# A change to a kernel

A Trainium2 kernel in raw Bass. Each change is traced through the code before it is run; then its result is given, and at the end why.

## The inputs

From the reference program:

~~~python
D_MODEL = 1024
BATCH = 1
SEQ = 512
DEPTH = 2
CTX_LEN = 256
GRID_W = 64
MIX_WIDTH = D_MODEL
RET_HEADS = 4
RET_WIDTH = MIX_WIDTH // 4
RET_DV = RET_WIDTH // RET_HEADS
RET_DK = RET_DV // 2
GLA_HEADS = 4
GLA_WIDTH = MIX_WIDTH // 4
GLA_DV = GLA_WIDTH // GLA_HEADS
GLA_DK = GLA_DV // 2
GLA_RANK = 16
GLA_TAU = 16.0
GQA_WIDTH = MIX_WIDTH - RET_WIDTH - GLA_WIDTH
GQA_HEAD_DIM = 64
GQA_HEADS = GQA_WIDTH // GQA_HEAD_DIM
GQA_KV_HEADS = 2
GQA_GROUP = GQA_HEADS // GQA_KV_HEADS
D_FF = 4 * D_MODEL
SCAN_CHUNK = 64
Q_BLOCK = 128
ROPE_BASE = 10000.0
NORM_EPS = 1e-6
IN_SPLIT_SIZES = (RET_HEADS * RET_DK, RET_HEADS * RET_DK, RET_WIDTH, RET_WIDTH,
                  GLA_HEADS * GLA_DK, GLA_HEADS * GLA_DK, GLA_WIDTH, GLA_WIDTH, 2 * GLA_RANK,
                  GQA_WIDTH, GQA_KV_HEADS * GQA_HEAD_DIM, GQA_KV_HEADS * GQA_HEAD_DIM)
IN_WIDTH = sum(IN_SPLIT_SIZES)
kernel_name = 'hybrid_ret_gla_gqa_prefix_dit_block'
_drawn_inputs = setup_inputs
def setup_inputs(seed: int = 0) -> dict:
    key = jax.random.key(seed)
    ks = jax.random.split(key, 20)
    nrm = lambda k, shape, s: jax.random.normal(k, shape, jnp.float32) * s
    ret_logit0 = jnp.asarray(np.log(2.0 ** (5.0 + np.arange(RET_HEADS)) - 1.0), dtype=jnp.float32)
    return {
        'x': nrm(ks[0], (BATCH, SEQ, D_MODEL), 1.0),
        'c': nrm(ks[1], (BATCH, D_MODEL), 1.0),
        'ctx': nrm(ks[2], (BATCH, CTX_LEN, D_MODEL), 1.0),
        'c_ctx': nrm(ks[3], (D_MODEL,), 1.0),
        'mod_w': nrm(ks[4], (DEPTH, D_MODEL, 6 * D_MODEL), 0.5 * D_MODEL ** -0.5),
        'mod_b': nrm(ks[5], (DEPTH, 6 * D_MODEL), 0.01),
        'attn_norm_g': 1.0 + nrm(ks[6], (DEPTH, D_MODEL), 0.05),
        'mlp_norm_g': 1.0 + nrm(ks[7], (DEPTH, D_MODEL), 0.05),
        'w_in': nrm(ks[8], (DEPTH, D_MODEL, IN_WIDTH), D_MODEL ** -0.5),
        'w_out': nrm(ks[9], (DEPTH, MIX_WIDTH, D_MODEL), MIX_WIDTH ** -0.5),
        'ret_decay_logit': ret_logit0 + nrm(ks[10], (DEPTH, 2, RET_HEADS), 0.01),
        'gla_gate_w': nrm(ks[11], (DEPTH, 2, GLA_RANK, GLA_HEADS * GLA_DK), GLA_RANK ** -0.5),
        'gla_gate_b': nrm(ks[12], (DEPTH, 2, GLA_HEADS * GLA_DK), 0.1),
        'qk_norm_g': 1.0 + nrm(ks[13], (DEPTH, 2, GQA_HEAD_DIM), 0.05),
        'mlp_w1': nrm(ks[14], (DEPTH, D_MODEL, D_FF), D_MODEL ** -0.5),
        'mlp_w2': nrm(ks[15], (DEPTH, D_FF, D_MODEL), D_FF ** -0.5),
        'final_norm_g': 1.0 + nrm(ks[16], (D_MODEL,), 0.05),
    }
def setup_inputs(seed=0):
    import zlib
    import numpy as np
    out = dict(_drawn_inputs(seed))
    spreads = {}
    factors = {'attn_norm_g': 2.922, 'gla_gate_b': 8.0, 'qk_norm_g': 8.0}
    for name, (base, spread) in spreads.items():
        noise = np.random.default_rng([zlib.crc32(name.encode()), seed]).standard_normal(out[name].shape)
        drawn = base * np.exp(spread * noise) if base else spread * noise
        out[name] = __import__('jax').numpy.asarray(drawn.astype(out[name].dtype))
    for name, factor in factors.items():
        out[name] = (out[name] * factor).astype(out[name].dtype)
    return out
~~~

## The kernel

This version passes the check below. Parts that the changes do not touch are left out, as marked.

~~~python
from contextlib import ExitStack
import concourse.bass as bass
from concourse import mybir
F32 = mybir.dt.float32
F32R = mybir.dt.float32r
ALU = mybir.AluOpType
ACT = mybir.ActivationFunctionType
AX = mybir.AxisListType
P = 128
D = 1024
KT = D // P
CTX, LAT = 256, 512
T = CTX + LAT
TT = T // P
DEPTH = 2
# ... lines 16 to 18 left out
NFG = FF // D
EPS = 1e-6
RING = 4
SLAB = 256
# ... lines 23 to 25 left out
QB = 256
KSCALE = DK ** -0.5
TAU = 16.0
W_IN = 2336
W_IN_SLABS = [(256, 256), (0, 256), (512, 256), (1024, 256), (1536, 32), (768, 256), (1280, 256),
              (2080, 256), (1568, 256), (1824, 256)]
(RET_V, RET_QK, RET_G, GLA_V, GLA_LOW, GLA_QK, GLA_G, ATT_KV, ATT_Q01, ATT_Q23) = range(10)
N_MOD = 6 * D // P
SH_A, SC_A, GT_A, SH_M, SC_M, GT_M = (KT * i for i in range(6))
COLS_C = 0
COLS_FG = 16
COLS_L = 24
L_MODB, L_AG, L_MG, L_QG, L_KG, L_GB, L_RD, L_N = 0, 48, 56, 64, 65, 66, 68, 70
def layer_program():
    win = [("w", "in", s) for s in range(len(W_IN_SLABS))]
    phases = {}
    phases["start"] = [("pm"[n % 2], 0, n) for n in range(8)]
# ... lines 43 to 59 stand in the diff
    return phases
# ... lines 61 to 90 stand in the diff
    repeats = {p: NFG if p.startswith("mlp") else 1 for p in order}
    first_slab, first_w, first_m = {}, {}, {}
    ns = nw = nm = 0
    is_mod = lambda s: s[0] != "w"
    for p in order:
        first_slab[p], first_w[p], first_m[p] = ns, nw, nm
        ns += repeats[p] * len(phases[p])
        nw += repeats[p] * sum(s[0] == "w" for s in phases[p])
        nm += repeats[p] * sum(is_mod(s) for s in phases[p])
    flat = [s[0] for p in order for _ in range(repeats[p]) for s in phases[p]]
    ctx = ExitStack()
    with ctx:
        def sb(name, shape, dt=F32, stack=ctx):
            return stack.enter_context(nc.sbuf_tensor(name, shape, dt))
        sems = {}
        def sem(name):
            if name not in sems:
                sems[name] = ctx.enter_context(nc.semaphore(name))
            return sems[name]
        xT = sb("xT", [P, KT, T])
        raw = sb("raw", [P, RING, KT, SLAB])
        w_hi = sb("w_hi", [P, 2, KT, P], F32R)
        w_lo = sb("w_lo", [P, 2, KT, P], F32R)
        rope = sb("rope", [P, 4, LAT])
        squares = sb("squares", [P, 5, P])
        cols = sb("cols", [P, COLS_L + DEPTH * L_N])
        gate_w = sb("gate_w", [32, DEPTH, 2, P])
        modv = sb("modv", [P, DEPTH, N_MOD, 2])
# ... lines 119 to 126 stand in the diff
            nsq = sb("nsq", [P, 2, T], F32, own)
            nacc = sb("nacc", [P, T], F32, own)
            nrs = sb("nrs", [P, T], F32, own)
        s_diag = sb("s_diag", [P, 2, NCH, 2 * DV])
        mask_f, mask_b, ident, ones, blocks = (squares[:, i, :] for i in range(5))
        with ExitStack() as own:
            g2 = sb("g2", [P, 2, T], F32, own)
            bcum = sb("bcum", [P, 2, T], F32, own)
            q_dec = sb("q_dec", [P, 2, T], F32, own)
            k_dec = sb("k_dec", [P, 2, T], F32, own)
            k2T = sb("k2T", [P, 2, TT, P], F32, own)
            state = sb("state", [P, 2, NCH, DV], F32, own)
            probs = sb("probs", [P, 2, 2, P], F32, own)
            ptmp = sb("ptmp", [P, 2, 2, P], F32, own)
            scan_mask = sb("scan_mask", [P, T], F32, own)
        with ExitStack() as own:
# ... lines 143 to 175 left out
        raw_ready = [sem(f"raw_ready{i}") for i in range(RING)]
        cols_ready, consts_ready, x_ready = sem("cols_ready"), sem("consts_ready"), sem("x_ready")
        w_hi_ready, w_lo_ready = sem("w_hi_ready"), sem("w_lo_ready")
        unit_done, unit_evacuated = sem("unit_done"), sem("unit_evacuated")
        mod_done, mod_evacuated = sem("mod_done"), sem("mod_evacuated")
        mod_acc_ready, mod_acc_step = sem("mod_acc_ready"), sem("mod_acc_step")
# ... lines 182 to 193 left out
        def phase_w(phase):
            return sum(s[0] == "w" for s in phases[phase])
        def at(phase, j, i):
            n = first_slab[phase] + j
            per = len(phases[phase])
            kinds = [s[0] for s in phases[phase]]
            assert repeats[phase] == 1 or per % RING == 0
            per_w = kinds.count("w")
            w = first_w[phase] + kinds[:j].count("w") + i * per_w
            m = first_m[phase] + j - kinds[:j].count("w") + i * (per - per_w)
            return n % RING, 16 * (n // RING + 1) + 16 * (per // RING) * i, 2 * w, m
        units_before_norm = {1: 2 * first_w["mlp0"], 2: 2 * first_w["in1"], 3: 2 * first_w["mlp1"],
                             4: 2 * (first_w["mlp1"] + 8 * NFG)}
        def cuts(t_from):
            return ((t_from, 512 - t_from), (512, T - 512))
        def spans(layer, item, half):
            if layer == 1 and not (item[1] == "in" and (item[2], half) in CTX_UNITS):
                return [(CTX, LAT, 0)]
            return [(0, 512, 0), (512, 256, 512)]
        CTX_UNITS = {(RET_V, 0), (RET_V, 1), (RET_QK, 1), (GLA_V, 0), (GLA_V, 1), (GLA_QK, 1), (GLA_LOW, 0), (ATT_KV, 0),
                     (ATT_KV, 1)}
        value_place = [4, 5, 6, 7, 7]
        turned = [ret_v[:, :, 0:P], ret_v[:, :, P:2 * P], gla_v[:, :, 0:P], gla_v[:, :, P:2 * P], att_v[:]]
        work = {p: work_items(phases[p]) for p in order}
        OUT_BANK, MAX_BANK = 6 * 512, 7 * 512
        def score_place(n):
            return psum[:, 3 * 512 * (n % 2):3 * 512 * (n % 2 + 1)]
        def attention_items(layer):
            return [(h, b, CTX // P if b == 0 else TT) for h in range(HQ) for b in range(layer, T // QB)]
        def before(layer, name):
# ... lines 224 to 239 stand in the diff
        def value_unit(layer, n):
            p = f"in{layer}"
            j = phases[p].index(("w", "in", (RET_V, RET_V, GLA_V, GLA_V, ATT_KV)[n]))
            return at(p, j, 0)[2] + (0, 1, 0, 1, 1)[n]
        def mod_number(phase, j):
            return j - [s[0] for s in phases[phase]][:j].count("w")
        block = ctx.enter_context(nc.Block())
        @block.sync
        def _(sp):
            sp.dma_start(cols[:], d["cols"]).then_inc(cols_ready, 16)
            sp.dma_start(squares[:], d["squares"]).then_inc(cols_ready, 16)
            def load(phase, j, i):
                item = phases[phase][j]
# ... lines 253 to 270 stand in the diff
                    src = d["mod_w"][item[1], item[2] + (4 * i if phase == "mlp0" else 0)]
                elif item[1] == "in":
                    c0, wd = W_IN_SLABS[item[2]]
                    dst, src = dst[:, 0:KT * wd], d["w_in"][layer, :, KT * c0:KT * (c0 + wd)]
                elif item[1] == "out":
# ... lines 276 to 282 stand in the diff
                    sp.compute_val(src.offset * 4)
                if n >= RING:
                    for sm, value in waits:
                        sp.wait_ge(sm, value)
# ... lines 287 to 293 stand in the diff
                    for j in range(len(phases[p])):
                        load(p, j, 0)
                        if p == "start" and j == 3:
                            sp.dma_start(xT[:], d["xT"]).then_inc(x_ready, 16)
                            sp.dma_start(gate_w[:], d["gate_w"]).then_inc(consts_ready, 16)
                            sp.dma_start(rope[:], d["rope"]).then_inc(consts_ready, 16)
            for k in range(KT):
                sp.wait_ge(sem("out_ready"), k + 1)
                sp.dma_start(d["out"][:, k, :], nout[:, k % 2, :]).then_inc(sem(f"out_stored{k % 2}"), 16)
            sp.wait_ge(sem("out_stored0"), 16 * KT // 2)
            sp.wait_ge(sem("out_stored1"), 16 * KT // 2)
        @block.tensor
        def _(pe):
            mm = nc.tensor.matmul
            def mod_slab(phase, j, i):
                slot, ready, _, m = at(phase, j, i)
                kind = phases[phase][j][0]
                if phase == "start" and j == 0:
                    pe.wait_ge(sem("silu_c_ready"), 1)
                if kind == "p":
                    pe.wait_ge(raw_ready[slot], ready)
                if phase != "start" or j >= 2:
# ... lines 316 to 326 stand in the diff
                    o = pair[3][:, 512 * par + 2 * t:512 * par + 2 * t + 2]
                    for k in range(KT):
                        last = mm(o, raw[:, slot, k, t * P:(t + 1) * P], silu_c[:, k, :], start=(k == 0), stop=(k == KT - 1))
                last.then_inc(mod_done, 1)
            def unit(phase, j, i, half, first):
                item = phases[phase][j]
                layer = int(phase[-1])
# ... lines 334 to 340 stand in the diff
                a_hi, a_lo = (u_hi, u_lo) if item[1] == "2" else (h_hi, h_lo)
                m = 32 if units_of(item) == 1 else P
                for k in range(KT):
                    if first:
                        if item[1] == "2":
                            pe.wait_ge(u_lo_ready, (KT * NFG * layer + k + 1) + KT * i)
                        else:
                            nh = KT * h_count[phase] + k + 1
                            pe.wait_ge(h_lo_ready, nh)
                    for n, (w, a) in enumerate(((w_hi, a_hi), (w_hi, a_lo), (w_lo, a_hi))):
                        for t0, width, c0 in spans(layer, item, half):
                            last = mm(out[0:m, c0:c0 + width], w[:, par, k, 0:m], a[:, k, t0:t0 + width],
                                      start=(k == 0 and n == 0), stop=(k == KT - 1 and n == 2))
                last.then_inc(unit_done, 2 if units_of(item) == 1 else 1)
            h_count = {"in0": 0, "out0": 1, "mlp0": 2, "in1": 3, "out1": 4, "mlp1": 5}
            def turn_values(layer, n):
                u_made = value_unit(layer, n)
                pe.wait_ge(unit_evacuated, u_made + 1)
                if n or layer:
                    pe.wait_ge(sem("values_copied"), 5 * layer + n)
                for t in range(TT):
                    last = nc.tensor.transpose(pair[2][:, t * P:(t + 1) * P], y[:, value_place[n], t * P:(t + 1) * P], ident)
                last.then_inc(sem("values_turned"), 1)
            def products(phase, i=0):
                for kind, j, *half in work[phase]:
                    if kind == "t":
# ... lines 367 to 373 stand in the diff
                for t0, width in cuts(CTX if n >= 3 else 0):
                    last = mm(pair[2][:, t0:t0 + width], ones, nacc[:, t0:t0 + width], start=True, stop=True)
                last.then_inc(sem("norm_sum_ready"), 1)
            def scans(layer, ty):
                S = lambda name: sem(f"{name}_{layer}_{ty}")
                v = (ret_v, gla_v)[ty]
                first = 0 if layer == 0 else CTX // P
                if ty == 1:
                    pe.wait_ge(unit_evacuated, 2 * first_w[f"in{layer}"] + 20)
                    for dr in range(2):
                        if dr == 0:
                            pe.wait_ge(sem(f"y_done_{layer}_0"), 1)
                        for t0, width in ((0, 512), (512, 256)):
                            last = mm(pair[2 + dr][:, t0:t0 + width], gate_w[:, layer, dr, :], low[:, t0:t0 + width],
                                      start=True, stop=True)
                        last.then_inc(S("z_ready"), 1)
# ... lines 390 to 416 left out
                def outputs(r):
# ... lines 418 to 426 left out
                    for c in (2 * t, 2 * t + 1):
                        for dr in range(2):
                            if c == (0, CTX // CH - 1)[dr]:
                                continue
# ... lines 431 to 451 left out
            def attention(layer):
# ... lines 453 to 462 left out
                items = attention_items(layer)
                def scores(n):
                    h, b, tiles = items[n]
# ... lines 466 to 470 left out
                    for k in range(tiles):
                        for m, kk in enumerate((kk_hi, kk_lo)):
# ... lines 473 to 484 left out
                def subtract_max(n):
                    pe.wait_ge(S("neg_diag_ready"), before(layer, "neg_diag_ready") + n + 1)
                    for k in range(items[n][2]):
# ... lines 488 to 490 left out
                def weigh(n, part):
                    h, b, tiles = items[n]
# ... lines 493 to 507 left out
                for n in range(len(items) + 2):
                    if n < len(items):
# ... lines 510 to 512 left out
                    if n + 1 < len(items):
# ... lines 514 to 516 left out
                    if n < len(items):
# ... lines 518 to 522 left out
            for layer in range(DEPTH):
                products(f"in{layer}")
                pe.wait_ge(unit_evacuated, 2 * first_w[f"in{layer}"] + 20)
                if layer == 0:
                    pe.wait_ge(mod_evacuated, first_m["out0"])
                scans(layer, 0)
                scans(layer, 1)
                attention(layer)
                products(f"out{layer}")
                norm_sum(2 * layer + 1)
                with pe.Fori(0, NFG - 1) as i:
                    products(f"mlp{layer}", i)
                products(f"mlp{layer}", NFG - 1)
                norm_sum(2 * layer + 2)
        @block.scalar
        def _(act):
            F = nc.scalar.activation
            def split_hi(phase, j, i, half):
                item = phases[phase][j]
# ... lines 542 to 548 stand in the diff
                    F(w_hi[:, 0, :, 0:32], src, ACT.Copy).then_inc(w_hi_ready, 2)
                else:
                    F(w_hi[:, half], raw[:, slot, :, half * P:(half + 1) * P], ACT.Copy).then_inc(w_hi_ready, 1)
            def run(phase, i=0):
                t_from = 0 if phase.endswith("0") else CTX
                layer = int(phase[-1]) if phase != "start" else 0
                for n, (kind, j, *half) in enumerate(work[phase]):
                    if kind == "t":
                        act.wait_ge(sem("values_turned"), 5 * layer + j + 1)
                        F(turned[j], pair[2][:, 0:T].rearrange("p (t c) -> p t c", t=TT), ACT.Copy).then_inc(
                            sem("values_copied"), 1)
                        continue
                    if kind != "u":
                        continue
                    half = half[0]
                    split_next(split_hi, phase, n, i)
                    item = phases[phase][j]
                    if item[1] == "1":
                        m = 2 * item[2] + half
                        cnt = (KT * NFG * layer + m + 1) + KT * i
                        _, _, u, _ = at(phase, j, i)
# ... lines 570 to 638 left out
            def attention(layer):
# ... lines 640 to 657 left out
                items = attention_items(layer)
                per = len(items) // 4
                def split_q(p):
                    act.wait_ge(S("q_ready"), before(layer, "q_ready") + p + 1)
                    if p >= 2:
                        act.wait_ge(S("att_scores_ready"), before(layer, "att_scores_ready") + per * (p - 1))
# ... lines 664 to 669 left out
                for n in range(len(items) + 2):
# ... lines 671 to 675 left out
                    if n < len(items):
                        act.wait_ge(S("shifted"), before(layer, "shifted") + n + 1)
                        width = QB * items[n][2]
# ... lines 679 to 683 left out
                    if n % per == 1 and n // per + 1 < HQ // 2:
                        split_q(n // per + 1)
            def root(S, layer, n, t_from):
                act.wait_ge(S("qsum_ready"), before(layer, "qsum_ready") + n + 1)
                if n >= 2:
                    act.wait_ge(S("qrs_used"), before(layer, "qrs_used") + n - 1)
                act_link(F(qrs[:, n % 2, t_from:], pair[n % 2][:, t_from:T], ACT.Ln, bias=EPS))
                F(qrs[:, n % 2, t_from:], qrs[:, n % 2, t_from:], ACT.Exp, scale=-0.5).then_inc(S("qrs_ready"), 1)
            def split_y(layer):
                t_from = 0 if layer == 0 else CTX
                act.wait_ge(sem("y_att_ready"), before(layer, "y_att_ready") + len(attention_items(layer)))
                for k in range(KT):
                    F(h_hi[:, k, t_from:], y[:, k, t_from:], ACT.Copy).then_inc(h_hi_ready, 1)
            nc.scalar.preload_act_table_set("natural_log_exp_and_others")
            act.wait_ge(cols_ready, 32)
            F(ones_r[:], ones, ACT.Copy).then_inc(sem("ones_r_ready"), 1)
            act.wait_ge(sem("ln_first"), 1)
# ... lines 701 to 707 stand in the diff
                scans(layer, 0)
                scans(layer, 1)
                attention(layer)
                split_y(layer)
                run(f"out{layer}")
                norm(2 * layer + 1, layer == 1)
                with act.Fori(0, NFG - 1) as i:
                    run(f"mlp{layer}", i)
                run(f"mlp{layer}", NFG - 1)
                norm(2 * layer + 2, layer == 1, final=(layer == 1))
        @block.vector
        def _(dve):
            V = nc.vector
            shuffles = {w: [(p // (2 * w)) * 2 * w + (p % (2 * w) + w) % (2 * w) for p in range(32)] for w in (8, 16)}
            def split_lo(phase, j, i, half):
                item = phases[phase][j]
                slot, ready, u, _ = at(phase, j, i)
                u = u + half
                dve.wait_ge(raw_ready[slot], ready)
                if units_of(item) == 1:
                    dve.wait_ge(w_hi_ready, u + 2)
                    src = raw[:, slot].rearrange("p k c -> p (k c)")[:, 0:KT * 32].rearrange("p (k c) -> p k c", k=KT)
                    V.tensor_tensor(w_lo[:, 0, :, 0:32], src, w_hi[:, 0, :, 0:32].bitcast(F32),
                                    ALU.subtract).then_inc(w_lo_ready, 2)
                else:
                    dve.wait_ge(w_hi_ready, u + 1)
                    V.tensor_tensor(w_lo[:, half], raw[:, slot, :, half * P:(half + 1) * P], w_hi[:, half].bitcast(F32),
                                    ALU.subtract).then_inc(w_lo_ready, 1)
            def in_target(s, half):
                if s == ATT_KV:
# ... lines 738 to 740 left out
                return y[:, {RET_V: 4, GLA_V: 6, RET_G: 0, GLA_G: 2, ATT_Q01: 4, ATT_Q23: 6}[s] + half]
            def evacuate(phase, j, i, half):
                item = phases[phase][j]
                layer = int(phase[-1])
                _, _, u, _ = at(phase, j, i)
                u = u + half
                ps = pair[half]
                sp = spans(layer, item, half)
                lat = len(sp) == 1
                if item[1] == "in":
                    if units_of(item) == 1:
# ... lines 752 to 756 left out
                    if item[2] in (ATT_KV, ATT_Q01, ATT_Q23):
                        turned_by_now = {ATT_KV: 4, ATT_Q01: 4, ATT_Q23: 5}[item[2]]
# ... lines 759 to 766 left out
                t_from = CTX if lat else 0
                if item[1] == "1":
                    cnt = (KT * NFG * layer + m + 1) + KT * i
                    dve.wait_ge(relu_ready, cnt)
                    full = u_full[:, half, t_from:]
                    V.tensor_tensor(full, full, ps[:, 0:T - t_from], ALU.mult).then_inc(unit_evacuated, 1)
                    dve.wait_ge(u_hi_ready, cnt)
                    V.tensor_tensor(u_lo[:, m, t_from:], full, u_hi[:, m, t_from:].bitcast(F32),
                                    ALU.subtract).then_inc(u_lo_ready, 1)
                    return
                gt = (GT_A if item[1] == "out" else GT_M) + m
                for t0, t1, s in ([] if lat else [(0, CTX, 1)]) + [(CTX, T, 0)]:
                    c0 = t0 - t_from
                    last = V.scalar_tensor_tensor(out=xT[:, m, t0:t1], in0=ps[:, c0:c0 + t1 - t0],
                                                  scalar=modv[:, layer, gt, s:s + 1], in1=xT[:, m, t0:t1],
                                                  op0=ALU.mult, op1=ALU.add)
# ... lines 783 to 801 stand in the diff
                            ins.then_inc(mod_acc_step, 1)
                ins.then_inc(mod_acc_ready, 1)
            def evacuate_mod(phase, j, i):
                item = phases[phase][j]
                _, _, _, m = at(phase, j, i)
                par = (first_m[phase] + mod_number(phase, j)) % 2
                dve.wait_ge(mod_done, m + 1)
                l = item[1]
                ps = pair[3][:, 512 * par:512 * par + 4].rearrange("p (t s) -> p t s", s=2)
                base = COLS_L + L_N * l + L_MODB
                n = item[2] + (4 * i if phase == "mlp0" else 0)
                if phase == "mlp0":
                    out = modv[:, l].rearrange("p (n t) s -> p n (t s)", t=2)[:, bass.ds(n, 1), :].rearrange("p n (t s) -> p (n t) s", s=2)
                    bias = cols[:, base:base + N_MOD].rearrange("p (n t) -> p n t", t=2)[:, bass.ds(n, 1), :]
                    bias = bias.rearrange("p n (t s) -> p (n t) s", s=1)
                else:
                    out = modv[:, l, 2 * n:2 * n + 2, :]
                    bias = cols[:, base + 2 * n:base + 2 * n + 2].rearrange("p (t s) -> p t s", s=1)
                V.tensor_tensor(out, ps, bias.to_broadcast([P, 2, 2]), ALU.add).then_inc(mod_evacuated, 1)
# ... lines 821 to 842 stand in the diff
                t_from = CTX if lat_only else 0
                rows = slice(t_from, T)
                l, sc = n // 2, (SC_A, SC_M)[n % 2]
                if not final:
                    g = cols[:, COLS_L + L_N * l + (L_AG, L_MG)[n % 2]:][:, 0:KT].rearrange("p (k s) -> p k s", s=1)
                    dve.wait_ge(mod_evacuated, {0: 8, 1: 24, 2: 48, 3: 48}[n])
                    dve_link(V.scalar_tensor_tensor(out=gain[:], in0=modv[:, l, sc:sc + KT, :], scalar=1.0,
                                                    in1=g.to_broadcast([P, KT, 2]), op0=ALU.add, op1=ALU.mult))
                for k in range(1, KT):
                    dve.wait_ge(sem("norm_sq_ready"), KT * n + k + 1)
                    a = nsq[:, 0, rows] if k == 1 else nacc[:, rows]
                    ins = V.tensor_tensor(nacc[:, rows], a, nsq[:, k % 2, rows], ALU.add)
                    ins.then_inc(sem("norm_sq_used"), 2 if k == 1 else 1)
                    dve.wait_ge(sem("norm_sq_used"), KT * n + k + 1)
                dve.wait_ge(sem("norm_rs_ready"), n + 1)
                for k in range(KT):
                    if final:
# ... lines 860 to 864 left out
                        continue
# ... lines 866 to 886 left out
            def rotate(x, table, width, done=None):
# ... lines 888 to 892 left out
                if done is None:
# ... lines 894 to 984 left out
            def attention(layer):
# ... lines 986 to 1005 left out
                items = attention_items(layer)
                per = len(items) // 4
# ... lines 1008 to 1014 left out
                def largest(n):
                    dve.wait_ge(S("att_scores_ready"), before(layer, "att_scores_ready") + n + 1)
                    width = QB * items[n][2]
                    V.tensor_reduce(mx[:, n % 2], score_place(n)[:, 0:width].rearrange("p (k q) -> p q k", q=QB), AX.X,
                                    ALU.max).then_inc(S("mx_ready"), 1)
                def negate_max(n):
                    dve.wait_ge(S("mx_turned"), before(layer, "mx_turned") + n + 1)
                    top = small[:, 2 * (n % 2):2 * (n % 2) + 2]
# ... lines 1023 to 1030 left out
                def take_out(n):
                    h, b, _ = items[n]
# ... lines 1033 to 1040 left out
                for n in range(len(items) + 2):
                    if n < len(items):
                        negate_max(n)
                    if n + 1 < len(items):
# ... lines 1045 to 1047 left out
                    if n % per == 1 and n // per + 1 < HQ // 2:
                        split_q(n // per + 1)
                dve.wait_ge(S("y_att_ready"), before(layer, "y_att_ready") + len(items))
# ... lines 1051 to 1056 left out
            V.memset(small[:], 0.0).then_inc(sem("small_clear"), 1)
            dve.wait_ge(sem("small_clear"), 1)
            dve.wait_ge(cols_ready, 32)
            for l in range(DEPTH):
                rd = COLS_L + L_N * l + L_RD
                last = V.scalar_tensor_tensor(out=small[:, 2 * l:2 * l + 2], in0=cols[:, rd:rd + 2], scalar=-1.0,
                                              in1=cols[:, rd:rd + 2], op0=ALU.mult, op1=ALU.min)
            last.then_inc(sem("ln_first"), 1)
            dve.wait_ge(sem("exp_c_ready"), 1)
            dve_link(V.tensor_scalar(silu_c[:], silu_c[:], 1.0, None, ALU.add))
            dve_link(V.reciprocal(silu_c[:], silu_c[:]))
            V.tensor_tensor(silu_c[:], silu_c[:], cols[:, 0:16].rearrange("p (k s) -> p k s", s=2),
                            ALU.mult).then_inc(sem("silu_c_ready"), 1)
            dve.wait_ge(sem("lgam_softplus"), 1)
            for l in range(DEPTH):
                rd = COLS_L + L_N * l + L_RD
# ... lines 1073 to 1079 stand in the diff
                run(f"in{layer}")
                dve.wait_ge(unit_evacuated, 2 * first_w[f"in{layer}"] + 20)
                scans(layer, 0)
                scans(layer, 1)
                attention(layer)
                split_y(layer)
                dve.wait_ge(mod_evacuated, (24, 48)[layer])
                run(f"out{layer}")
                norm(2 * layer + 1, layer == 1)
                with dve.Fori(0, NFG - 1) as i:
                    run(f"mlp{layer}", i)
                run(f"mlp{layer}", NFG - 1)
                norm(2 * layer + 2, layer == 1, final=(layer == 1))
        @block.gpsimd
        def _(pool):
            for layer in range(DEPTH):
# ... lines 1096 to 1108 left out
def kernel(**inputs):
# ... lines 1110 to 1113 left out
    a = {k: np.asarray(v) for k, v in inputs.items()}
# ... lines 1115 to 1117 left out
    def slabs(w, groups):
        lead, cols = w.shape[:-2], w.shape[-1]
        w = w.reshape(lead + (groups, KT, P, cols // SLAB, SLAB))
        n = len(lead)
        w = w.transpose(tuple(range(n + 1)) + (n + 3, n + 2, n + 1, n + 4))
        return np.ascontiguousarray(w).reshape(lead + (groups, cols // SLAB, P, KT * SLAB))
    arrays = {}
    arrays["xT"] = tiles(np.concatenate([a["ctx"][0], a["x"][0]], axis=0).T)
    arrays["mod_w"] = slabs(a["mod_w"], 1)[:, 0]
    arrays["w_out"] = slabs(a["w_out"], 1)[:, 0]
    w1 = a["mlp_w1"].reshape(DEPTH, D, NFG, D).transpose(0, 2, 1, 3)
    arrays["w_1"] = slabs(w1, 1)[:, :, 0].reshape(DEPTH * NFG, 4, P, KT * SLAB)
    arrays["w_2"] = slabs(a["mlp_w2"], NFG).reshape(DEPTH * NFG, 4, P, KT * SLAB)
# ... lines 1131 to 1157 left out
    arrays["squares"] = np.ascontiguousarray(np.stack(
        [same & (j <= i), same & (j > i), i == j, np.ones((P, P)), (i // 64 == j // 64) / 64.0], axis=1).astype(f))
    nc = bacc.Bacc("TRN2", target_bir_lowering=False, num_devices=1)
    drams = {k: nc.dram_tensor(f"in_{k}", v.shape, mybir.dt.float32, kind="ExternalInput").ap() for k, v in arrays.items()}
    drams["out"] = nc.dram_tensor("out", (P, KT, LAT), mybir.dt.float32, kind="ExternalOutput").ap()
    build(nc, drams)
    r = run(nc, [{f"in_{k}": v for k, v in arrays.items()}], core_ids=[0])
    return r.results[0]["out"].transpose(2, 1, 0).reshape(1, LAT, D)
~~~

## The check

Each version is built for the chip and then run in the instruction-level simulator with its race detector on. The run must end, and the outputs must be finite and agree with the reference within bounds. A version can fail by a data race, a semaphore race, a deadlock, NaN or inf, wrong values, a read of memory that it has not written, or a refusal by the build. The simulator fills memory that was never written with NaN and refuses most reads of bytes that still belong to an earlier tile.

## Change 1, to the kernel above

~~~diff
--- before.py
+++ after.py
@@ -43,17 +43,19 @@
     rest = [("m", 0, n) for n in range(8, 24)]
     mixed = []
     for s, slab in enumerate(win):
-        mixed.append(slab)
-        take = 2 if s < 6 else 1
-        mixed += rest[:take]
+        take = units_of(slab)
+        mixed += rest[:1] + [slab] + rest[1:take]
         rest = rest[take:]
     assert not rest
     phases["in0"] = mixed
     m = [("m", 1, n) for n in range(8)]
     w = [("w", "out", s) for s in range(4)]
-    phases["out0"] = [w[0], m[0], m[1], w[1], m[2], m[3], m[4], m[5], m[6], w[2], w[3], m[7]]
-    phases["mlp0"] = [("w", "1", 0), ("w", "1", 1), ("m", 1, 8), ("w", "1", 2), ("w", "1", 3), ("m", 1, 9),
-                      ("w", "2", 0), ("w", "2", 1), ("m", 1, 10), ("w", "2", 2), ("w", "2", 3), ("m", 1, 11)]
+    phases["out0"] = [m[0], w[0], m[1], m[2], w[1], m[3], m[4], w[2], m[5], m[6], w[3], m[7]]
+    phases["mlp0"] = []
+    for matrix in "12":
+        w1 = [("w", matrix, s) for s in range(4)]
+        m1 = [("m", 1, 8 + 2 * (matrix == "2") + s) for s in range(2)]
+        phases["mlp0"] += [w1[0], m1[0], w1[1], w1[2], m1[1], w1[3]]
     phases["in1"] = win
     phases["out1"] = w
     phases["mlp1"] = [("w", "1", s) for s in range(4)] + [("w", "2", s) for s in range(4)]
@@ -61,30 +63,32 @@
 def units_of(item):
     return 1 if item[1:] == ("in", GLA_LOW) else 2
 def work_items(slabs):
-    out, waiting, values = [], [], []
+    out, seen, summed, values = [], [], [], []
     made = 0
     for j, item in enumerate(slabs):
-        if item[0] != "w":
-            waiting.append((item[0], j))
-            if j + 1 < len(slabs) and slabs[j + 1][0] != "w":
-                continue
-            at = [n for n, o in enumerate(out) if o[0] == "u"]
-            halves = [n for n in at if out[n][1] == out[at[-1]][1]] if at else []
-            if len(halves) == 2 and len(waiting) > 1:
-                out[halves[0] + 1:halves[0] + 1] = waiting[:len(waiting) // 2]
-                out += waiting[len(waiting) // 2:]
-            else:
-                out += waiting
-            waiting = []
-            continue
-        for half in range(units_of(item)):
-            out.append(("u", j, half))
-            if values:
-                out.append(("t", values.pop()))
-            if item[1] == "in" and (item[2] in (RET_V, GLA_V) or (item[2], half) == (ATT_KV, 1)):
-                values.append(made)
-                made += 1
-    return out
+        if item[0] == "p":
+            out += [("s", j + 1), ("p", j), ("m", j + 1)]
+        elif item[0] == "m":
+            if not (j and slabs[j - 1][0] == "p") and ("s", j) not in out:
+                seen.append(j)
+        else:
+            for half in range(units_of(item)):
+                out.append(("u", j, half))
+                if values:
+                    out.append(("t", values.pop()))
+                if item[1] == "in" and (item[2] in (RET_V, GLA_V) or (item[2], half) == (ATT_KV, 1)):
+                    values.append(made)
+                    made += 1
+                out += [("m", summed.pop())] if summed else []
+                if half == 1 and not seen and slabs[j + 1:] and slabs[j + 1][0] == "m":
+                    seen.append(j + 1)
+                if seen:
+                    summed.append(seen.pop(0))
+                    out.append(("s", summed[0]))
+    for j in seen:
+        out += [("m", k) for k in summed] + [("s", j)]
+        summed = [j]
+    return out + [("m", k) for k in summed]
 def build(nc, d):
     phases = layer_program()
     order = ["start", "in0", "out0", "mlp0", "in1", "out1", "mlp1"]
@@ -119,8 +123,8 @@
         silu_c = sb("silu_c", [P, KT, 2])
         gain = sb("gain", [P, KT, 2])
         lgam = sb("lgam", [P, DEPTH, 2])
-        small = sb("small", [P, 64])
-        mod_acc = sb("mod_acc", [P, 2, SLAB])
+        small = sb("small", [P, 4])
+        mod_acc = sb("mod_acc", [P, 2, 2, SLAB])
         ones_r = sb("ones_r", [P, P], F32R)
         decs = sb("decs", [P, 2, NCH])
         with ExitStack() as own:
@@ -224,16 +228,19 @@
             per_layer = {"qsq_ready": 5, "qsum_ready": 5, "qrs_ready": 5, "qrs_used": 5, "q_ready": 4, "qq_hi_ready": 4,
                          "qq_lo_ready": 4, "k_ready": 1, "kk_hi_ready": 1, "kk_lo_ready": 1, "v_ones_ready": 1}
             return layer * per_layer.get(name, len(attention_items(0)))
-        def m_by_dve(m, phase, j, i):
-            return m - 4 if phase != "start" else j // 2
+        def ahead(kind, phase, j, i):
+            return flat[:first_slab[phase] + j].count(kind) + i * [s[0] for s in phases[phase]].count(kind)
+        def first_weights(phase):
+            return [s[0] for s in phases[phase]].index("w")
         def split_next(split, phase, n, i):
             later = [o for o in work[phase][n + 1:] if o[0] == "u"]
             if later:
                 split(phase, later[0][1], i, later[0][2])
             elif repeats[phase] > 1 and not (isinstance(i, int) and i == repeats[phase] - 1):
-                split(phase, 0, i + 1, 0)
+                split(phase, first_weights(phase), i + 1, 0)
             elif order.index(phase) + 1 < len(order):
-                split(order[order.index(phase) + 1], 0, 0, 0)
+                following = order[order.index(phase) + 1]
+                split(following, first_weights(following), 0, 0)
         def place_states(copy, h, dr):
             rows = slice(32 * h, 32 * h + 32)
             return copy(s_diag[rows, dr, :, DV * (h % 2):DV * (h % 2) + DV], state[rows, dr])
@@ -253,18 +260,15 @@
                 slot, _, _, _ = at(phase, j, i)
                 n = first_slab[phase] + j
                 if n >= RING:
-                    before = flat[:n - RING + 1]
-                    per = len(phases[phase])
-                    step = {kind: 0 for kind in "wmp"}
-                    if repeats[phase] > 1:
-                        for r in range(1, repeats[phase]):
-                            now, nxt = flat[:n + (r - 1) * per - RING + 1], flat[:n + r * per - RING + 1]
-                            found = {kind: nxt.count(kind) - now.count(kind) for kind in "wmp"}
-                            assert r == 1 or found == step, "the slab pattern changes into the loop"
-                            step = found
-                    waits = [(sm, each * before.count(kind) - less + each * step[kind] * i)
+                    used = lambda kind, r: flat[:n + r * len(phases[phase]) - RING + 1].count(kind)
+                    if isinstance(i, int):
+                        before, step = {kind: used(kind, i) for kind in "wmp"}, {kind: 0 for kind in "wmp"}
+                    else:
+                        step = {kind: used(kind, 2) - used(kind, 1) for kind in "wmp"}
+                        before = {kind: used(kind, 1) - step[kind] for kind in "wmp"}
+                    waits = [(sm, each * before[kind] - less + each * step[kind] * i)
                              for sm, each, less, kind in ((mod_done, 2, 1, "p"), (mod_acc_ready, 1, 0, "m"),
-                                                          (w_lo_ready, 2, 0, "w")) if before.count(kind)]
+                                                          (w_lo_ready, 2, 0, "w")) if before[kind]]
                 layer = int(phase[-1]) if phase != "start" else 0
                 dst = raw[:, slot].rearrange("p k c -> p (k c)")
                 if item[0] != "w":
@@ -276,7 +280,7 @@
                     src = d["w_out"][layer, item[2]]
                 else:
                     src = d["w_" + item[1]][layer * NFG + i, item[2]]
-                if repeats[phase] > 1:
+                if not isinstance(i, int):
                     for _, value in waits:
                         if not isinstance(value, int):
                             sp.compute_val(value)
@@ -287,7 +291,9 @@
                 sp.dma_start(dst, src).then_inc(raw_ready[slot], 16)
             for p in order:
                 if repeats[p] > 1:
-                    with sp.Fori(0, repeats[p]) as i:
+                    for j in range(len(phases[p])):
+                        load(p, j, 0)
+                    with sp.Fori(1, repeats[p]) as i:
                         for j in range(len(phases[p])):
                             load(p, j, i)
                 else:
@@ -316,11 +322,12 @@
                     pe.wait_ge(mod_evacuated, m - 1)
                 par = (first_m[phase] + mod_number(phase, j)) % 2
                 if kind == "m":
-                    pe.wait_ge(mod_acc_ready, m_by_dve(m, phase, j, i) + 1)
+                    pe.wait_ge(mod_acc_ready, ahead("m", phase, j, i) + 1)
+                    acc = mod_acc[:, ahead("m", phase, j, 0) % 2]
                     for t in range(2):
                         for s in range(2):
                             last = mm(pair[3][:, 512 * par + 2 * t + s:512 * par + 2 * t + s + 1],
-                                      mod_acc[:, s, t * P:(t + 1) * P], ones[:, 0:1], start=True, stop=True)
+                                      acc[:, s, t * P:(t + 1) * P], ones[:, 0:1], start=True, stop=True)
                     last.then_inc(mod_done, 1)
                     return
                 for t in range(2):
@@ -334,7 +341,7 @@
                 _, _, u, _ = at(phase, j, i)
                 u = u + half
                 pe.wait_ge(w_lo_ready, u + 1)
-                if not (phase == "in0" and j == 0):
+                if not (phase == "in0" and item[2] == 0):
                     pe.wait_ge(unit_evacuated, u - 1)
                 par = half
                 out = pair[par]
@@ -367,7 +374,7 @@
                         turn_values(int(phase[-1]), j)
                     elif kind == "u":
                         unit(phase, j, i, half[0], half[0] == 0 and phases[phase][j][2] == 0)
-                    else:
+                    elif kind != "s":
                         mod_slab(phase, j, i)
             def norm_sum(n):
                 pe.wait_ge(sem("norm_sq_used"), KT * (n + 1))
@@ -542,7 +549,7 @@
                 slot, ready, u, _ = at(phase, j, i)
                 u = u + half
                 act.wait_ge(raw_ready[slot], ready)
-                if not (phase == "in0" and j == 0):
+                if not (phase == "in0" and item[2] == 0):
                     act.wait_ge(unit_done, u - 1)
                 if units_of(item) == 1:
                     src = raw[:, slot].rearrange("p k c -> p (k c)")[:, 0:KT * 32].rearrange("p (k c) -> p k c", k=KT)
@@ -701,7 +708,7 @@
             act_link(F(lgam[:, :, :], small[:, 0:4].rearrange("p (l d) -> p l d", l=2), ACT.Exp))
             F(lgam[:, :, :], lgam[:, :, :], ACT.Ln, bias=1.0).then_inc(sem("lgam_softplus"), 1)
             F(silu_c[:], cols[:, 0:16].rearrange("p (k s) -> p k s", s=2), ACT.Exp, scale=-1.0).then_inc(sem("exp_c_ready"), 1)
-            split_hi("in0", 0, 0, 0)
+            split_hi("in0", first_weights("in0"), 0, 0)
             norm(0, False)
             for layer in range(DEPTH):
                 run(f"in{layer}")
@@ -783,19 +790,24 @@
                 last.then_inc(unit_evacuated, 1)
             def sum_mod(phase, j, i):
                 slot, ready, _, m = at(phase, j, i)
-                dm = m_by_dve(m, phase, j, i)
-                if phase == "start" and j == 1:
-                    dve.wait_ge(sem("silu_c_ready"), 1)
+                n = ahead("m", phase, j, i)
+                if repeats[phase] > 1:
+                    dve.wait_ge(mod_done, m - 1)
                 else:
-                    dve.wait_ge(mod_done, m)
+                    mods = [k for k in flat if k != "w"]
+                    earlier = [x for x in range(m) if mods[x] == "m"]
+                    if len(earlier) >= 2:
+                        dve.wait_ge(mod_done, earlier[-2] + 1)
+                    elif not earlier:
+                        dve.wait_ge(sem("silu_c_ready"), 1)
                 dve.wait_ge(raw_ready[slot], ready)
                 for k in range(KT):
                     for s in range(2):
-                        a = mod_acc[:, s, :]
+                        a = mod_acc[:, ahead("m", phase, j, 0) % 2, s, :]
                         if k == 0:
                             ins = V.tensor_scalar(a, raw[:, slot, k, :], silu_c[:, k, s:s + 1], None, ALU.mult)
                         else:
-                            dve.wait_ge(mod_acc_step, 2 * (KT - 1) * dm + 2 * (k - 1) + s + 1)
+                            dve.wait_ge(mod_acc_step, 2 * (KT - 1) * n + 2 * (k - 1) + s + 1)
                             ins = V.scalar_tensor_tensor(out=a, in0=raw[:, slot, k, :], scalar=silu_c[:, k, s:s + 1],
                                                          in1=a, op0=ALU.mult, op1=ALU.add)
                         if k < KT - 1:
@@ -821,22 +833,24 @@
             def run(phase, i=0):
                 todo = None
                 items = work[phase]
+                early = None
                 for n, (kind, j, *half) in enumerate(items):
                     if kind == "u":
                         split_next(split_lo, phase, n, i)
-                        if n + 1 < len(items) and items[n + 1][0] == "m":
-                            if todo is not None:
-                                evacuate_mod(phase, todo, i)
-                            sum_mod(phase, items[n + 1][1], i)
-                            todo = items[n + 1][1]
+                        if todo is not None:
+                            evacuate_mod(phase, todo, i)
+                            todo = None
+                        behind = [later[0] for later in items[n + 1:]]
+                        if "s" in behind and "u" not in behind[:behind.index("s")]:
+                            early = n + 1 + behind.index("s")
+                            sum_mod(phase, items[early][1], i)
                         evacuate(phase, j, i, half[0])
+                    elif kind == "s" and n != early:
+                        sum_mod(phase, j, i)
                     elif kind in "mp":
-                        if todo != j:
-                            if todo is not None:
-                                evacuate_mod(phase, todo, i)
-                            if kind == "m":
-                                sum_mod(phase, j, i)
-                            todo = j
+                        if todo is not None:
+                            evacuate_mod(phase, todo, i)
+                        todo = j
                 if todo is not None:
                     evacuate_mod(phase, todo, i)
             def norm(n, lat_only, final=False):
@@ -1073,7 +1087,7 @@
                 dve_link(V.scalar_tensor_tensor(out=lgam[:, l, :], in0=cols[:, rd:rd + 2], scalar=0.0, in1=lgam[:, l, :],
                                                 op0=ALU.min, op1=ALU.subtract))
             run("start")
-            split_lo("in0", 0, 0, 0)
+            split_lo("in0", first_weights("in0"), 0, 0)
             norm(0, False)
             dve.wait_ge(consts_ready, 32)
             for layer in range(DEPTH):
~~~

### Trace

1. Hunks in order.
- `layer_program`: new slab orders for in0, out0, mlp0.
- `work_items`: a new "s" item (sum) is separated from "m" (matmul).
- `small` goes from 64 to 4 columns; `mod_acc` gains a leading slot index of 2.
- `m_by_dve` becomes `ahead`; `first_weights` is added; `split_next` uses it.
- SP `load`: new wait counts, and trip 0 is peeled out of the loop.
- PE `mod_slab` reads `mod_acc[:, ahead(...) % 2]`; the first-slab test is now `item[2] == 0`; "s" is skipped.
- ACT takes the same test and start index.
- DVE `sum_mod` gets new `mod_done` waits; `run` gets new sum and evacuate placement.

2. Is the in0 list complete? `take` is 2 except for slab 4. Slabs 0 to 3 use 8 of `rest`, slab 4 makes 9, slabs 5, 6, 7 make 15, slab 8 takes the sixteenth, slab 9 none. `assert not rest` holds. There are 26 slabs: m0 w1 m2 m3 w4 m5 m6 w7 m8 m9 w10 m11 m12 w13 m14 w15 m16 m17 w18 m19 m20 w21 m22 m23 w24 w25. mlp0 has 12 slabs, so `per % RING == 0` holds, and its mod numbers 8..11 plus 4*i cover 8..23. The total is 8+16+8+16 = 48, as the `mod_evacuated` constants 8, 24, 48 ask.

3. `work_items` by hand.
- start: s1 p0 m1 s3 p2 m3 and so on.
- in0: u(1,0) s0; u(1,1) t0 m0 s2; u(4,0) t1 m2 s3; u(4,1) m3 s5; ...; u(10,0) m8 s9; u(10,1) t2 m9 s11; u(13) m11 s12 (a t comes before m11); u(15,0) m12 s14; ...; u(24,0) t4 m22 s23; u(24,1) m23; then u(25,*). Every mod appears once as s and once as m, in ascending order.
- out0 ends u(10,1) m9 s11, and the tail adds m11.
- mlp0: u(0,0) u(0,1) s1 u(2,0) m1 u(2,1) u(3,0) u(3,1) s4 u(5,0) m4, and likewise s7/m7 and s10/m10.
The t items keep their place right after the next u, so the order of values is intact.

4. Could a sum overwrite `mod_acc` before the PE has read it? Slot is the sum number mod 2.
- start: sum 0 (m=1) has no earlier sum and waits `silu_c_ready`. Sum 1 (m=3) writes the untouched slot 1. Sum 2 (m=5) has earlier [1,3] and waits `mod_done` 2, which covers mod 1, slot 0's reader. Sum 3 waits 4, covering mod 3.
- in0: m=8 is sum 4, slot 0, last user m=5; `earlier[-2]` is 5, so the wait is 6. m=9 waits 8, covering mod 7.
- mlp0: `mod_done, m - 1` covers mod m-2, the slot's last user since all mods there are "m". Four mods per trip keep the compile-time slot `ahead(..., 0) % 2` valid for each i.
The PE uses the same index and waits `mod_acc_ready` at `ahead + 1`. Sums issue in ascending order, so `mod_acc_step` at 14n + 2(k-1) + s + 1 stays exact. No overwrite.

5. Does the DVE run each sum exactly once? At a u, `behind` finds the next "s" if no u intervenes, sums it before `evacuate`, and stores `early`; the later "s" visit is skipped by `n != early`. Every s in in0, out0, mlp0 follows a u, so this path covers them. In start there is no u, so `early` is None and the plain branch runs.

6. Start in order on the DVE: s1, p0 (todo 0), m1 evacuates 0, s3, p2 evacuates 1, m3 evacuates 2, s5 (needs `mod_done` 2), and so on. The PE's mod m needs `mod_evacuated` m-1. Before s7 (wait 4), mod 3 needs evacuation count 2 and sum 1; evacuations 0 to 2 came before s5. No cycle.

7. Is there a deadlock between the in0 ring and the splits? Load of slab n waits for everything through n-4.
- `split_lo("in0", 1)` before the norm needs slab 9, whose load needs only start slabs.
- At u(1,0): split (1,1), s0, evacuate.
- At u(1,1): split (4,0) needs slab j=4 loaded, which waits j=0, summed already.
- At u(4,1): split (7,0) needs j≤3; s3 ran at u(4,0). Its `w_hi` needs `unit_done` 3, that is u(4,0); on the PE that sits behind t0, whose unit was evacuated at u(1,0), and m0, whose sum was at u(1,0).
- At u(10,1): split (13) needs j≤9; s9 ran at u(10,0).
- At u(13): split (15,0) needs j≤11; s11 ran at u(10,1). It also needs `unit_done` 9, so u(13) itself. The PE reaches u(13) past m9, which needs s9 and evacuation of m6, both done.
- At u(25,1): split of out0 j=1 needs in0 j≤23; s23 ran at u(24,0).
This closes by the order of sums.

8. Does `evacuate_mod` run before the PE can issue that mod? m0 becomes todo after u(1,1) and is awaited at u(4,0). On the PE it follows u(1,1) and t0, and needs step 4's sum. The split ahead of it, (4,1), waits `unit_done` 2, also before m0. In mlp0, m1 is awaited at u(2,1), and the PE places it after u(2,0), whose operands were split at u(0,1). The final m23 is evacuated at u(25,0), so the PE's `mod_evacuated` 24 before the scans is met. out0's m11 is evacuated by the tail.

9. PSUM: mods use `pair[3]` at 512*par, alternating banks, and mod m waits for m-2's evacuation, so PE writes and DVE reads are in different banks. out0's first mod now follows u(1,1), later than before. Its first unit waits `h_lo_ready`, which follows `split_y`, after attention. No collision, in the sense of the Trainium skill's PSUM page, which lets no two engines touch one bank and quadrant at once.

10. SP counts in mlp0. Trip 0 uses integers from `used(kind, 0)`. In the loop, `before = used(1) - step`, so i=1 gives used(1), i=2 used(2), and i=3 follows because the window from r=1 lies wholly in the repeated phase (first+j+9 onward; for mlp1 first+j+5). For "p" the value is 2*4-1 = 7 with step 0. `Fori(1, repeats)` covers 1..3, so no slab is loaded twice. Within a trip: split (5,0) needs j≤1, s1 done; (8,0) needs j≤4, s4 at u(3,1); (11,0) needs j≤7, s7 at u(6,1); (2,0) of the next trip needs j≤10, s10 at u(9,1).

11. `item[2] == 0` in in0 picks RET_V at j=1, both halves, exactly the first two units. `first_weights` gives 1 for in0 and out0, 0 elsewhere.

12. Space: `mod_acc` grows by 2048 bytes and `small` shrinks by 240, net 1808 per partition; many buffers are in left-out lines, so no total can be formed. Printed uses of `small` are columns 0:4 and `2 * (n % 2)` plus 2, at most 4; uses in left-out lines cannot be checked.

13. Weighing: no printed line yields a fault. The riskiest new access is the DVE writing a `mod_acc` slot with a PE read possibly outstanding, closed by `dve.wait_ge(mod_done, earlier[-2] + 1)` and, in mlp0, `m - 1`. Remaining doubt is space and unseen users of `small`. The forecast is a pass.

Verdict before the run: it passes the check (chance of passing: 83 in 100).

### Result

The version passed the check.

## Why change 1 passed

A near version deadlocked:

~~~text
DeadlockException: Deadlock detected!
simulate(): machine quiescent with 13 timeline(s) still parked — deadlock:
  Core 0: DVE waits for SP, SP waits for DVE.
  The program has branches, so an instruction said to be still to come may never run.
  Core 0: DVE is stuck at I-10019 (EventSemaphore, just before kernel.py:739): raw_ready1 (Sem101) is 48 and must be >= 64. SP I-89 (DMACopy, kernel.py:289) would add 16, but SP is stuck at it; 21 more instructions would add to it.
[cut]
~~~

From that version to this one:

~~~diff
--- before.py
+++ after.py
@@ -45,5 +45,5 @@
     for s, slab in enumerate(win):
         take = units_of(slab)
-        mixed += rest[:take] + [slab]
+        mixed += rest[:1] + [slab] + rest[1:take]
         rest = rest[take:]
     assert not rest
@@ -51,5 +51,5 @@
     m = [("m", 1, n) for n in range(8)]
     w = [("w", "out", s) for s in range(4)]
-    phases["out0"] = [m[0], m[1], w[0], m[2], m[3], w[1], m[4], m[5], w[2], m[6], m[7], w[3]]
+    phases["out0"] = [m[0], w[0], m[1], m[2], w[1], m[3], m[4], w[2], m[5], m[6], w[3], m[7]]
     phases["mlp0"] = []
     for matrix in "12":
@@ -70,5 +70,5 @@
             out += [("s", j + 1), ("p", j), ("m", j + 1)]
         elif item[0] == "m":
-            if not (j and slabs[j - 1][0] == "p"):
+            if not (j and slabs[j - 1][0] == "p") and ("s", j) not in out:
                 seen.append(j)
         else:
@@ -81,4 +81,6 @@
                     made += 1
                 out += [("m", summed.pop())] if summed else []
+                if half == 1 and not seen and slabs[j + 1:] and slabs[j + 1][0] == "m":
+                    seen.append(j + 1)
                 if seen:
                     summed.append(seen.pop(0))
~~~

The easiest place to break was the cycle between DVE and the four-slot ring. In DVE's `run`, `split_next(split_lo, phase, n, i)` comes before `sum_mod`, while SP reloads a slot only after slab n-4 is consumed; for an "m" slab that is a `mod_acc_ready` increment from a DVE sum.

In the passing version `mixed += rest[:1] + [slab] + rest[1:take]` and the look-ahead `seen.append(j + 1)` keep each such sum at least one unit ahead of the split that needs it. At u(1,1) the split of slab 4 needs slab 0, summed at u(1,0). At u(4,1) the split of slab 7 needs slab 3, summed at u(4,0).

The near version put m0 m1 before w2. At u(2,1) DVE split slab 5 first, yet s1 stood after that split. Slab 5 is overall slab 13: slot 1, target 16·4 = 64. Its load waits for overall slab 9, which is m1. The message shows `raw_ready1` at 48 and needing 64, with "DVE waits for SP, SP waits for DVE"; slab 5 is a weight slab, and in the printed DVE code only `split_lo` waits for one, so the wait is `split_lo`'s.

The new slab order alone would not suffice: without look-ahead s3 falls behind the split of slab 7 (not run). The rule is in the code and fits the message.

On a chip. No chip run of this version is shown, and a pass in the simulator leaves that open.

The trace in hindsight. The forecast was right. Step 7 decided it, on the sum order listed in step 3: slab 4 needs j=0, slab 7 needs j≤3, slab 13 needs j≤9, slab 15 needs j≤11, and out0's first weights need in0 j≤23. Step 7 stops at out0's first split, and out0's own splits were not walked; they recount cleanly: slab 4 needs j=0, summed at u(1,0), slab 7 needs j≤3, summed at u(4,0), slab 10 needs j≤6, summed at u(7,0), and mlp0's slab 0 needs out0 j≤8, summed at u(7,1). Step 13 ranked the `mod_acc` overwrite as riskiest, whereas the near version broke on the ring. The result settles step 12's open doubts, space and unseen users of `small`. Step 10's three loop trips rest on a left-out `FF`.

To carry over. When slabs of a load ring are reordered, or the work that frees a slot moves, check for each wait on slab n that the release of slab n-RING, where the waiting engine itself makes it, is issued earlier on that engine.
